# A change to a kernel

A Trainium2 kernel in Tile. Each change is traced through the code before it is run; then its result is given, and at the end why.

## The inputs

From the reference program:

~~~python
D_MODEL = 1024
BATCH = 1
SEQ = 1024
DEPTH = 1
HEAD_DIM = 64
N_ATTN_HEADS = 8
N_GMLP_GROUPS = 8
D_ATTN = N_ATTN_HEADS * HEAD_DIM
D_GMLP = N_GMLP_GROUPS * HEAD_DIM
D_MIX = D_ATTN + D_GMLP
D_IN = 3 * D_ATTN + 2 * D_GMLP
DILATIONS = ((128, 1), (512, 4), (2048, 16))
ROPE_THETA = 500000.0
ROPE_DIM = HEAD_DIM // 4
CHUNK = 128
D_FF = 2816
CONV_WIDTH = 3
D_PLE = 256
LN_EPS = 1e-5
ALPHA = (2.0 * DEPTH) ** 0.25
BETA = (8.0 * DEPTH) ** -0.25
NEG_INF = -1e30
kernel_name = "hybrid_dilated_attn_gmlp_deepnorm_layer"
_first_inputs = setup_inputs
_narrow_inputs = setup_inputs
~~~

The reference program's inputs, by name, type and shape:

~~~text
x: float32 [1, 1024, 1024]
p: float32 [1, 1, 1024, 256]
positions: int32 [1, 1024]
w_in: float32 [1, 1024, 2560]
ln_z_g: float32 [1, 512]
ln_z_b: float32 [1, 512]
w_s: float32 [1, 8, 128, 128]
b_s: float32 [1, 8, 128]
w_o: float32 [1, 1024, 1024]
ln1_g: float32 [1, 1024]
ln1_b: float32 [1, 1024]
w_ff_a: float32 [1, 1024, 2816]
w_ff_b: float32 [1, 1024, 2816]
conv_w: float32 [1, 3, 2816]
conv_b: float32 [1, 2816]
w_ff_down: float32 [1, 2816, 1024]
ln2_g: float32 [1, 1024]
ln2_b: float32 [1, 1024]
w_ple_gate: float32 [1, 1024, 1024]
b_ple_gate: float32 [1, 1024]
w_ple_in: float32 [1, 256, 1024]
ln3_g: float32 [1, 1024]
ln3_b: float32 [1, 1024]
~~~

## The kernel

This version passes the check below. Parts that the changes do not touch are left out, as marked.

~~~python
import collections
import math
from contextlib import ExitStack
import concourse.bass as bass
import concourse.tile as tile
from concourse import mybir
from concourse._compat import with_exitstack
import concourse._compat as _compat
def _warn_once_fixed(msg, *args, **kwargs):
    kwargs.pop("level", None)
    pass
_compat.warn_once_per_call_stack = _warn_once_fixed
_compat.log.warn_once_per_call_stack = _warn_once_fixed
try:
    import concourse.bass as _b
    _b.log.warn_once_per_call_stack = _warn_once_fixed
except Exception:
    pass
F32 = mybir.dt.float32
F32R = mybir.dt.float32r
I32 = mybir.dt.int32
AF = mybir.ActivationFunctionType
OP = mybir.AluOpType
PSUM = bass.MemoryType.PSUM
DRAM = bass.MemoryType.DRAM
S = 1024
DM = 1024
NT = S // 128
KB = DM // 128
H = 8
DH = 64
DFF = 2816
NF = DFF // 128
NG = NF // 2
DPLE = 256
ALPHA = 2.0 ** 0.25
EPS = 1e-5
NEG = -1e30
INV_FREQ = [1.0, 0.1939227432012558, 0.03760603070259094, 0.007292664609849453,
            0.0014142135623842478, 0.00027424818836152554, 5.3182957344688475e-05,
            1.0313385246263351e-05]
MAGIC = 12582912.0
TWO_PI = (6.28125, 0.0019350051879882812, 3.0199159819567e-07)
PI_CLAMP = 3.1415925
@with_exitstack
def hybrid_layer(ctx, tc, x, xT, pT, pos, w_in, ln_z_g, ln_z_b, w_sT, b_sT, w_o,
# ... lines 47 to 49 left out
    PE, ACT, DVE, POOL, SP = nc.tensor, nc.scalar, nc.vector, nc.gpsimd, nc.sync
    ctx.enter_context(tc.manual_schedule())
    consts = ctx.enter_context(tc.tile_pool(name="consts", bufs=1))
    pool = ctx.enter_context(tc.tile_pool(name="pool", bufs=1))
    small = ctx.enter_context(tc.tile_pool(name="small", bufs=2))
    dram = ctx.enter_context(tc.tile_pool(name="dram", bufs=1, space=DRAM))
    def big(shape, dt, name):
        return pool.tile(shape, dt, name=name, tag="L", bufs=3)
    def page(shape, dt, name):
        return pool.tile(shape, dt, name=name, tag="pg", bufs=24)
    def wpage(shape, dt, name):
        return pool.tile(shape, dt, name=name, tag="w", bufs=12)
    def rawpage(shape):
        return pool.tile(shape, F32, name="raw", tag="raw", bufs=2)
    psR = ctx.enter_context(tc.tile_pool(name="psR", bufs=1, space=PSUM, side="right"))
    psL, n_t, n_d = [], [0], [0]
    def psum_left(name):
        close_psum()
        cm = tc.tile_pool(name=name, bufs=2, space=PSUM)
        psL.extend([cm.__enter__(), cm])
    def close_psum():
        if psL:
            psL[1].__exit__(None, None, None)
            psL.clear()
    def ps1(tag):
        if tag == "T":
            tag = ("D1", "B", "B")[n_t[0] % 3]
            n_t[0] += 1
        if tag == "P":
            return psL[0].tile([128, 512], F32, name=tag, tag=tag, bufs=4)
        if tag in ("S", "O"):
            return psL[0].tile([128, 512], F32, name=tag, tag=tag, bufs=2)
        return psR.tile([128, 512], F32, name=tag, tag=tag, bufs=2 if tag == "B" else 1)
    def psA(name):
        return psL[0].tile([128, 1024], F32, name=name, tag="A", bufs=2)
    def psB(name):
        return ps1("B")
    def psD(name):
        n_d[0] += 1
        return ps1(f"D{(n_d[0] + 1) % 2}")
    def copy(eng, dst, src):
        if eng is ACT:
            ACT.activation(dst, src, AF.Copy)
        else:
            eng.tensor_copy(dst, src)
    def split(hi, lo, src, hi_eng=ACT, lo_eng=DVE):
        copy(hi_eng, hi, src)
        lo_eng.tensor_tensor(lo, src, hi.bitcast(F32), OP.subtract)
    def load_w(src, shape, name, hi_eng=ACT, lo_eng=POOL, parts=1, alloc=wpage):
        raw = rawpage(shape)
        hi = alloc(shape, F32R, name + "h")
        lo = alloc(shape, F32R, name + "l")
        n = shape[1] // parts
        for q in range(parts):
            SP.dma_start(raw[:, q * n:(q + 1) * n], src[:, q * n:(q + 1) * n])
        for q in range(parts):
            sl = slice(q * n, (q + 1) * n)
            split(hi[:, sl], lo[:, sl], raw[:, sl], hi_eng, lo_eng)
        return hi, lo
    def mm3(ps, sh, sl, mh, ml, first, last):
        PE.matmul(ps, sh, mh, start=first, stop=False)
        PE.matmul(ps, sh, ml, start=False, stop=False)
        PE.matmul(ps, sl, mh, start=False, stop=last)
    def bcast(dst, vec, n, eng=SP):
        eng.dma_start(dst, bass.AP(tensor=vec.tensor, offset=vec.offset, ap=[[0, 128], [1, n]]))
        return dst
    ctx.callback(close_psum)
    psum_left("psA1")
    ident = consts.tile([128, 128], F32, name="ident")
    mask = consts.tile([128, S], F32, name="mask")
    posi = consts.tile([128, NT], I32, name="posi")
    inv = consts.tile([128, 8], F32, name="inv")
    bs = consts.tile([128, H], F32, name="bs")
    cw = consts.tile([128, NF, 4], F32, name="cw")
    warm = wpage([128, 512], mybir.dt.bfloat16, "warm")
    DVE.memset(warm, 0.0)
    neghalf = consts.tile([128, 1], F32, name="neghalf")
    POOL.memset(neghalf, -0.5)
    negone = consts.tile([128, 2], F32, name="negone")
    POOL.memset(negone, -1.0)
    cos_t = consts.tile([128, NT, 8], F32, name="cos_t")
    sin_t = consts.tile([128, NT, 8], F32, name="sin_t")
    def ln_stats(src, n, eps=EPS):
        nch = n // 512
        st = small.tile([128, 2, 6], F32, name="st", bufs=2)
        for c in range(nch):
            DVE.bn_stats(st[:, c, :], src[:, c * 512:(c + 1) * 512])
        return ln_rs(st[:, 0:nch, :], eps)
    def ln_rs(st, eps):
        mv = small.tile([128, 2], F32, name="mv", bufs=3)
        DVE.bn_aggr(mv, st)
        rs = small.tile([128, 1], F32, name="rs", bufs=3)
        POOL.tensor_scalar(rs, mv[:, 1:2], eps, None, op0=OP.add)
        POOL.tensor_tensor(rs, rs, neghalf, OP.pow)
        return mv, rs
    def ln_dve(dst, src, mv, rs, g_bc, b_bc):
        DVE.scalar_tensor_tensor(dst, src, mv[:, 0:1], g_bc, op0=OP.subtract, op1=OP.mult)
        DVE.scalar_tensor_tensor(dst, dst, rs[:, 0:1], b_bc, op0=OP.mult, op1=OP.add)
    def ln_act_pool(dst, src, mv, rs, g_bc, b_bc):
        nb = small.tile([128, 1], F32, name="nb", bufs=2)
        DVE.scalar_tensor_tensor(nb, mv[:, 0:1], -1.0, rs, op0=OP.mult, op1=OP.mult)
        ACT.activation(dst, src, AF.Identity, bias=nb[:, 0:1], scale=rs[:, 0:1])
        POOL.tensor_tensor(dst, dst, g_bc, OP.mult)
        POOL.tensor_tensor(dst, dst, b_bc, OP.add)
    x1acc_d = dram.tile([NT, 128, DM], F32, name="x1acc_d")
    x1_d = dram.tile([NT, 128, DM], F32, name="x1_d")
    hid_d = dram.tile([NG, 128, 7, 512], F32, name="hid_d")
    xr, xh, xl, wr = {}, {}, {}, {}
    def load_x(kh, th, k):
        kk, c = divmod(k, 2)
        if c == 0:
            xr[kh, th, kk] = page([128, 2, 512], F32, "xr")
        SP.dma_start(xr[kh, th, kk][:, c, :], xT[kh, th, :, k, :])
    def load_win(g, kh, k):
        kk, c = divmod(k, 2)
        if c == 0:
            wr[g, kh, kk] = wpage([128, 2, 512], F32, "wr")
        SP.dma_start(wr[g, kh, kk][:, c, :], w_in[g, 2 * kh + kk, :, c, :])
    def blk4(d, a, b, k):
        return d[a, b, k // 2][:, k % 2, :]
    def split_x(kh, tp):
        h = xh[kh, tp] = page([128, 4, 256], F32R, "xh")
        l = xl[kh, tp] = page([128, 4, 256], F32R, "xl")
        for kk in range(2):
            src = xr[kh, tp // 2, kk][:, :, (tp % 2) * 256:(tp % 2 + 1) * 256]
            split(h[:, 2 * kk:2 * kk + 2], l[:, 2 * kk:2 * kk + 2], src, ACT, POOL)
    def xs(a, k, i):
        return a[k // 4, i // 2][:, k % 4, (i % 2) * 128:(i % 2 + 1) * 128]
    class Loader:
        def __init__(self, srcs, shape, name, lo_eng=POOL):
            self.srcs, self.shape, self.name, self.lo_eng = srcs, shape, name, lo_eng
            self.done = []
        def load(self, n=1):
            for _ in range(n):
                self.done.append(load_w(self.srcs[len(self.done)], self.shape, self.name, lo_eng=self.lo_eng))
        def __getitem__(self, k):
            return self.done[k]
    def group(g, lo_eng=DVE):
        return Loader([w_in[g, s] for s in range(4)], [128, 2, 512], "wi", lo_eng)
    for k in range(4):
        load_win(3, 0, k)
        load_x(0, 0, k)
    for k in range(4):
        load_win(3, 1, k)
        load_x(1, 0, k)
    for k in range(4):
        load_x(0, 1, k)
        load_x(1, 1, k)
        load_win(4, 0, k)
    for k in range(4):
        load_win(4, 1, k)
    gbz = page([128, 2, 512], F32, "gbz")
    bcast(gbz[:, 0, :], ln_z_g, 512)
    bcast(gbz[:, 1, :], ln_z_b, 512)
    SP.dma_start(ident, c_id)
    SP.dma_start(bs, b_sT)
    SP.dma_start(posi, pos)
    bcast(inv, c_inv, 8)
    SP.dma_start(cw, conv)
    SP.dma_start(mask, c_mask)
    wsr = rawpage([128, H, 128])
    SP.dma_start(wsr, w_sT)
    u = big([128, NT, 512], F32, "u")
    znh = big([128, NT, 512], F32R, "znh")
    znl = big([128, NT, 512], F32R, "znl")
    zb = [page([128, 2, 512], F32, "z") for _ in range(4)]
    ch, s3 = [], []
    aop, bop = {}, {}
    def in_quads(k):
        return ([blk4(xr, kh, th, k) for th, kh in ((0, 0), (0, 1), (1, 0), (1, 1))]
                + [blk4(wr, g, kh, k) for kh, g in ((0, 3), (0, 4), (1, 3), (1, 4))])
    def in_add(n):
        if n >= 28:
            return
        p, k = divmod(n, 4)
        a11, a12, a21, a22, b11, b12, b21, b22 = in_quads(k)
        if p == 2 and k % 2 == 0:
            ch.append(page([128, 2, 512], F32, "ch"))
        if p == 4 and k % 2 == 0:
            s3.append(rawpage([128, 2, 512]))
        c = ch[k // 2][:, k % 2, :] if p >= 2 else None
        if p == 2:
            POOL.tensor_tensor(c, a21, a22, OP.add)
            DVE.tensor_tensor(b11, b12, b11, OP.subtract)
        elif p == 3:
            POOL.tensor_tensor(c, c, a11, OP.subtract)
            DVE.tensor_tensor(b11, b22, b11, OP.subtract)
        elif p == 4:
            POOL.tensor_tensor(s3[k // 2][:, k % 2, :], a11, a21, OP.subtract)
            DVE.tensor_tensor(b12, b22, b12, OP.subtract)
        elif p == 5:
            POOL.tensor_tensor(b21, b21, b11, OP.subtract)
        elif p == 6:
            POOL.tensor_tensor(c, a12, c, OP.subtract)
    def in_prep(n):
        if n >= 28:
            return
        p, k = divmod(n, 4)
        a11, a12, a21, a22, b11, b12, b21, b22 = in_quads(k)
        c = ch[k // 2][:, k % 2, :] if p >= 2 else None
        d = s3[k // 2][:, k % 2, :] if p == 4 else None
        A = aop[n] = page([128, 2, 512], F32R, "aop")
        B = bop[n] = (wpage if n % 5 < 2 else page)([128, 2, 512], F32R, "bop")
        split(A[:, 0], A[:, 1], (a11, a12, c, c, d, a22, c)[p])
        split(B[:, 0], B[:, 1], (b11, b21, b11, b11, b12, b21, b22)[p], ACT, DVE if p < 2 else POOL)
    banks = {}
    def in_evac(p, t):
        b = banks[p][t]
        z0, z1, u0, u1 = zb[t // 2][:, t % 2, :], zb[2 + t // 2][:, t % 2, :], u[:, t, :], u[:, 4 + t, :]
        if p == 0:
            copy(ACT, z0, b)
        for q, dst, src in ((1, u0, z0), (2, z1, z0), (3, u1, z0), (3, z0, z1), (4, z1, z0), (4, u1, u1),
                            (5, u1, u1), (6, z0, z0)):
            if p == q:
                DVE.tensor_tensor(dst, src, b, OP.add)
        for q, dst in ((1, u0), (4, z1), (5, u1), (6, z0)):
            if p == q:
                ACT.activation(dst, dst, AF.Gelu)
        if p in (4, 6):
            z_new.append(t if p == 6 else 4 + t)
    z_new, z_prev = [], []
    def z_step():
        if z_prev:
            i, zz, stats = z_prev.pop()
            ln_dve(zz, zz, *stats, gbz[:, 0, :], gbz[:, 1, :])
            split(znh[:, i, :], znl[:, i, :], zz)
        if z_new:
            i = z_new.pop(0)
            zz = zb[i // 2][:, i % 2, :]
            z_prev.append((i, zz, ln_stats(zz, 512)))
    wt = psA("zA")
    for _ in range(10):
        PE.matmul(wt[:, 0:512], warm[:, 0:128], warm, start=True, stop=True)
    for n in range(4):
        in_prep(n)
    WOL = Loader([w_o[4 + k] for k in range(4)], [128, 1024], "wol", POOL)
    for n in range(28):
        p, k = divmod(n, 4)
        if k == 0:
            if p % 2 == 0:
                pa = [psA("zA"), psA("zA")]
                banks[p] = [pa[t // 2][:, (t % 2) * 512:(t % 2 + 1) * 512] for t in range(4)]
            else:
                banks[p] = [psB("zB"), psB("zB"), psD("zD"), psD("zD")]
        A, B = aop.pop(n), bop.pop(n)
        for t in range(4):
            ts = slice(t * 128, (t + 1) * 128)
            mm3(banks[p][t], A[:, 0, ts], A[:, 1, ts], B[:, 0], B[:, 1], k == 0, k == 3)
        if p:
            in_evac(p - 1, k)
        in_add(n + 5)
        in_prep(n + 4)
        if n == 8:
            POOL.affine_select(wsr, wsr, pattern=[[0, H], [1, 128]], compare_op=OP.is_ge, fill=0.0,
                               base=0, channel_multiplier=-1)
            wsh = wpage([128, H, 128], F32R, "wsh")
            wsl = wpage([128, H, 128], F32R, "wsl")
            split(wsh, wsl, wsr)
        if n > 20:
            z_step()
    for t in range(4):
        in_evac(6, t)
    z_step()
    def dense_pair(j, W, pa):
        for k in range(KB):
            mh = W[k // 2][0][:, k % 2, :]
            ml = W[k // 2][1][:, k % 2, :]
            for t in range(2):
                i = 2 * j + t
                mm3(pa[:, t * 512:(t + 1) * 512], xs(xh, k, i), xs(xl, k, i), mh, ml, k == 0, k == KB - 1)
            yield
    def run(gen):
        for _ in gen:
            pass
    def gmlp(ch):
        for g in range(H):
            ps = (psB if g % 2 else psD)("gps")[:, 0:256]
            psv = ps.rearrange("p (c d) -> p c d", c=4)
            cs, gs = slice(4 * ch, 4 * ch + 4), slice(g * 64, (g + 1) * 64)
            mm3(psv, wsh[:, g, :], wsl[:, g, :], znh[:, cs, gs], znl[:, cs, gs], True, True)
            uv = u[:, cs, gs]
            DVE.scalar_tensor_tensor(uv, psv, bs[:, g:g + 1], uv, op0=OP.add, op1=OP.mult)
            yield
    gms = {}
    def gm_T(i):
        gt = psB("gt")
        for k in range(4):
            PE.transpose(gt[:, k * 128:(k + 1) * 128], u[:, i, k * 128:(k + 1) * 128], ident)
        gm = page([128, 2, 512], F32R, "gm")
        split(gm[:, 0, :], gm[:, 1, :], gt)
        gms[i] = gm
    def wo_mm(ps, a, hf, WO):
        cs = slice(hf * 512, (hf + 1) * 512)
        for k in range(4):
            mm3(ps, a(0, k), a(1, k), WO[k][0][:, cs], WO[k][1][:, cs], k == 0, k == 3)
    Wv = group(2)
    Wv.load(1)
    xrs = {}
    def wo_low(i):
        gm = gms.pop(i)
        xr = page([128, DM], F32, "xres")
        ACT.dma_start(xr, x[i * 128:(i + 1) * 128, :])
        for hf in range(2):
            ps = psD("wops")
            wo_mm(ps, lambda hl, k: gm[:, hl, k * 128:(k + 1) * 128], hf, WOL)
            xsl = xr[:, hf * 512:(hf + 1) * 512]
            DVE.scalar_tensor_tensor(xsl, xsl, ALPHA, ps, op0=OP.mult, op1=OP.add)
        for q in list(xrs):
            ACT.dma_start(x1acc_d[q], xrs.pop(q))
        xrs[i] = xr
    run(gmlp(1))
    WOL.load(4)
    gm_T(4)
    gm_T(5)
    wo_order = [4, 5, 6, 7, 0, 1, 2, 3]
    for n, i in enumerate(wo_order):
        if n == 3:
            run(gmlp(0))
            gm_T(0)
            gm_T(1)
        wo_low(i)
        if n < 2 or 3 < n < 6:
            gm_T(wo_order[n + 2])
        if n < 2:
            z_step()
            z_step()
        if n == 4:
            Wv.load(1)
        split_x(n % 2, n // 2)
    Wv.load(2)
    for q in list(xrs):
        ACT.dma_start(x1acc_d[q], xrs.pop(q))
    rp = page([128, 3, NT, 8], F32, "rp")
    posf, ang, nn = rp[:, 0, 0, :], rp[:, 1], rp[:, 2]
    DVE.tensor_copy(posf, posi)
    DVE.tensor_tensor(ang, posf[:, :, None].to_broadcast([128, NT, 8]),
                      inv[:, None, :].to_broadcast([128, NT, 8]), OP.mult)
    for sc in (1024.0, 1.0):
        DVE.tensor_scalar(nn, ang, 1.0 / (2.0 * math.pi * sc), MAGIC, op0=OP.mult, op1=OP.add)
        DVE.tensor_scalar(nn, nn, -MAGIC, None, op0=OP.add)
        for cc in TWO_PI:
            DVE.scalar_tensor_tensor(ang, nn, -cc * sc, ang, op0=OP.mult, op1=OP.add)
    DVE.tensor_scalar(ang, ang, PI_CLAMP, -PI_CLAMP, op0=OP.min, op1=OP.max)
    ACT.activation(sin_t, ang, AF.Sin)
    DVE.tensor_scalar(nn, ang, -1.0, None, op0=OP.mult)
    DVE.tensor_tensor(nn, nn, ang, OP.max)
    DVE.tensor_scalar(nn, nn, -1.0, math.pi / 2, op0=OP.mult, op1=OP.add)
    ACT.activation(cos_t, nn, AF.Sin)
    KE = big([128, 4, S], F32R, "KE")
    KO = big([128, 4, S], F32R, "KO")
    VL = big([128, 4, H, 128], F32R, "VL")
    VP = {}
    def vs(kb):
        if kb < 4:
            return VL[:, kb]
        if kb not in VP:
            VP[kb] = page([128, H, 128], F32R, "VP")
        return VP[kb]
    W = Wv
    Wk = group(1)
    for j in range(4):
        pa = psA("vps")
        run(dense_pair(j, W, pa))
        if j == 1:
            Wk.load(2)
        if j == 3:
            Wk.load(2)
        for t in range(2):
            v = vs(2 * j + t)
            split(v[:, :, 0:64], v[:, :, 64:128], pa[:, t * 512:(t + 1) * 512].rearrange("p (h d) -> p h d", h=H))
    def rope(tok, j):
        tv = tok.rearrange("p a (h d) -> p a h d", h=H)
        cb = cos_t[:, 2 * j:2 * j + 2, None, :].to_broadcast([128, 2, H, 8])
        sb = sin_t[:, 2 * j:2 * j + 2, None, :].to_broadcast([128, 2, H, 8])
        r = page([128, 4, 2, H, 8], F32, "rt")
        x1 = tv[:, :, :, 0:8]
        x2 = tv[:, :, :, 8:16]
        POOL.tensor_tensor(r[:, 0], x1, cb, OP.mult)
        POOL.tensor_tensor(r[:, 1], x2, sb, OP.mult)
        POOL.tensor_tensor(r[:, 2], x2, cb, OP.mult)
        POOL.tensor_tensor(r[:, 3], x1, sb, OP.mult)
        POOL.tensor_tensor(x1, r[:, 0], r[:, 1], OP.subtract)
        POOL.tensor_tensor(x2, r[:, 2], r[:, 3], OP.add)
    def tok_T(tok, t, tag="B"):
        kt = ps1(tag)
        for k in range(4):
            PE.transpose(kt[:, k * 128:(k + 1) * 128], tok[:, t, k * 128:(k + 1) * 128], ident)
        return kt.rearrange("p (a b) -> p a b", a=4)
    def k_post(j, tok, t):
        kt = tok_T(tok, t)
        ts = slice((2 * j + t) * 128, (2 * j + t + 1) * 128)
        copy(ACT, KE[0:64, :, ts], kt[0:64])
        copy(ACT, KO[64:128, :, ts], kt[64:128])
        DVE.tensor_tensor(KE[64:128, :, ts], kt[0:64], KE[0:64, :, ts].bitcast(F32), OP.subtract)
        DVE.tensor_tensor(KO[0:64, :, ts], kt[64:128], KO[64:128, :, ts].bitcast(F32), OP.subtract)
    QE, QO, QL = {}, {}, {}
    def q_post(j, t):
        tok = q_toks[j]
        if t == 0:
            QE[j] = page([128, 4, 256], F32R, "qe")
            QO[j] = page([128, 4, 256], F32R, "qo")
            QL[j] = page([128, 4, 256], F32R, "ql")
        qe, qo, ql = QE[j], QO[j], QL[j]
        kt = tok_T(tok, t, "T")
        ts = slice(t * 128, (t + 1) * 128)
        copy(ACT, qe[0:64, :, ts], kt[0:64])
        copy(ACT, qo[64:128, :, ts], kt[64:128])
        copy(ACT, qo[0:64, :, ts], kt[64:128])
        def rest():
            copy(DVE, qe[64:128, :, ts], kt[0:64])
            DVE.tensor_tensor(ql[0:64, :, ts], kt[0:64], qe[0:64, :, ts].bitcast(F32), OP.subtract)
            DVE.tensor_tensor(ql[64:128, :, ts], kt[64:128], qo[64:128, :, ts].bitcast(F32), OP.subtract)
        return rest
    W = Wk
    Wq = group(0)
    post = None
    for j in range(4):
        pa = psA("kps")
        g = dense_pair(j, W, pa)
        if post is not None:
            for t in range(2):
                for _ in range(5 - 3 * t):
                    next(g)
                k_post(*post, t)
        run(g)
        if j == 1:
            Wq.load(2)
        if j == 3:
            Wq.load(2)
        tok = page([128, 2, 512], F32, "tok")
        ACT.activation(tok.rearrange("p a b -> p (a b)"), pa, AF.Copy)
        rope(tok, j)
        post = (j, tok)
    W = Wq
    q_toks = {}
    def q_dense(j):
        tok = page([128, 2, 512], F32, "tok")
        for t in range(2):
            ps = ps1("O") if j == 1 and t == 1 else ps1("D0")
            i = 2 * j + t
            for k in range(KB):
                mm3(ps, xs(xh, k, i), xs(xl, k, i), W[k // 2][0][:, k % 2, :], W[k // 2][1][:, k % 2, :],
                    k == 0, k == KB - 1)
                if k % 2 == 1 and k < KB - 1:
                    yield
            ACT.activation(tok[:, t, :], ps, AF.Copy, scale=0.125)
            yield
        rope(tok, j)
        q_toks[j] = tok
    pa = psA("qps")
    g = dense_pair(0, W, pa)
    for t in range(2):
        for _ in range(5 - 3 * t):
            next(g)
        k_post(*post, t)
    run(g)
    q_toks[0] = page([128, 2, 512], F32, "tok")
    ACT.activation(q_toks[0].rearrange("p a b -> p (a b)"), pa, AF.Copy, scale=0.125)
    rope(q_toks[0], 0)
    psum_left("psSO")
    WOU = []
    def load_wou():
        for k in range(4):
            raw = rawpage([128, DM])
            hi = wpage([128, DM], F32R, "wouh")
            lo = wpage([128, DM], F32R, "woul")
            WOU.append((hi, lo))
            SP.dma_start(raw, w_o[k])
            if k:
                yield
            for hf in range(2):
                cs = slice(hf * 512, (hf + 1) * 512)
                copy(ACT, hi[:, cs], raw[:, cs])
                yield
                POOL.tensor_tensor(lo[:, cs], raw[:, cs], hi[:, cs].bitcast(F32), OP.subtract)
            if k == 0:
                yield
    unit_state = {}
    mixes = {}
    def unit_PV(I, h, m, pt):
        st = unit_state[I, h]
        if m == 0:
            st["o"] = ps1("O")
        o = st["o"]
        for kb in (2 * m, 2 * m + 1):
            full = kb <= 2 * I
            src = (kb - 2 * m) * 256
            osl = o[:, 0:256] if full else o[:, 128:256]
            wd = 256 if full else 128
            v = vs(kb)[:, h, :]
            for hl in range(2):
                PE.matmul(osl, v, pt[:, hl, src:src + wd], start=kb == 0 and hl == 0,
                          stop=kb == 2 * I + 1 and hl == 1)
    def unit_out(I, h):
        st = unit_state.pop((I, h))
        o = st["o"]
        p, odd = divmod(h, 2)
        if h == 0:
            mixes[I] = wpage([128, 4, 256], F32, "mixf")
        r, r2 = (slice(64, 128), slice(0, 64)) if odd else (slice(0, 64), slice(64, 128))
        ot = small.tile([128, 256], F32, name="ot", bufs=1)
        copy(ACT, ot[r], o[r2, 0:256])
        mix = mixes[I][r, p, :]
        later.append(lambda: DVE.tensor_tensor(mix, o[r, 0:256], ot[r], OP.add))
    x1 = {}
    lnp = []
    def ln1_gen(i, quick):
        xr = x1[i]
        st = small.tile([128, 2, 6], F32, name="st", bufs=2)
        for c in range(2):
            DVE.bn_stats(st[:, c, :], xr[:, c * 512:(c + 1) * 512])
            if not quick:
                yield
        mv = small.tile([128, 2], F32, name="mv", bufs=3)
        DVE.bn_aggr(mv, st)
        rs = small.tile([128, 1], F32, name="rs", bufs=3)
        POOL.tensor_scalar(rs, mv[:, 1:2], EPS, None, op0=OP.add)
        POOL.tensor_tensor(rs, rs, neghalf, OP.pow)
        if quick:
            ln_dve(xr, xr, mv, rs, *lnp)
            SP.dma_start(x1_d[i], xr)
            return
        yield
        nb = small.tile([128, 1], F32, name="nb", bufs=2)
# ... lines 574 to 587 left out
    def advance():
        for g in list(sides):
            if next(g, "end") == "end":
                sides.remove(g)
    mix_hl = {}
    def mix_pages():
        return wpage([128, 4, 256], F32R, "mixh"), wpage([128, 4, 256], F32R, "mixl")
    def early_mix(I):
        mh, ml = mix_hl[I] = mix_pages()
        mf = mixes[I]
        copy(ACT, mh[:, 0:3], mf[:, 0:3])
        later.append(lambda: DVE.tensor_tensor(ml[:, 0:3], mf[:, 0:3], mh[:, 0:3].bitcast(F32), OP.subtract))
    def wo_up(I):
        if not lnp:
            lnp.append(bcast(page([128, DM], F32, "g1"), ln1_g, DM))
            lnp.append(bcast(page([128, DM], F32, "b1"), ln1_b, DM))
        mf = mixes.pop(I)
        mh, ml = mix_hl.pop(I, None) or mix_pages()
        for t in range(2):
            xr = x1[2 * I + t] = page([128, DM], F32, "x1")
            SP.dma_start(xr, x1acc_d[2 * I + t])
        for ps in ((slice(3, 4),) if I == 3 else (slice(0, 2), slice(2, 4))):
            copy(ACT, mh[:, ps], mf[:, ps])
            yield "stop"
            DVE.tensor_tensor(ml[:, ps], mf[:, ps], mh[:, ps].bitcast(F32), OP.subtract)
# ... lines 613 to 627 left out
    def s_chunks(I):
        out = []
        for part in range(2):
            n = (2 * I + part + 1) * 128
            out += [(part, c0, min(512, n - c0), c0 + 512 >= n) for c0 in range(0, n, 512)]
        return out
    def unit_S(I, h, chunk):
# ... lines 635 to 640 left out
        K = KO if odd else KE
        r = slice(64, 128) if odd else slice(0, 64)
        q_lo = QL[I][r, p, ts]
        if part == 0 and c0 == 0:
            st["den"] = small.tile([128, 2], F32, name="den", bufs=5)
            st["nmx"] = small.tile([128, 4], F32, name="nmx", bufs=5)
# ... lines 647 to 668 left out
        def ttr():
            DVE.tensor_tensor_reduce(dst, o, mask[:, m0:m0 + w_], op0=OP.add, op1=OP.min,
                                     accum_out=acc, scale=-1.0, scalar=prev)
        return ttr
    def unit_exp(I, h, part):
        st = unit_state[I, h]
        ACT.activation(st[part], st[part], AF.Exp, bias=st["m", part], scale=-1.0,
                       accum_out=st["den"][:, part:part + 1])
    def unit_norm(I, h):
        st = unit_state[I, h]
        rd = small.tile([128, 2], F32, name="rd", bufs=4)
        POOL.tensor_tensor(rd, st["den"], negone, OP.pow)
        for part in range(2):
            POOL.tensor_scalar(st[part], st[part], rd[:, part:part + 1], 1.0, op0=OP.mult, op1=OP.mult)
    def unit_T(I, h, m):
        st = unit_state[I, h]
        pp = ps1("T")
        blocks = [(0, 2 * m), (1, 2 * m)] + ([(0, 2 * m + 1)] if m < I else []) + [(1, 2 * m + 1)]
        for n, (part, kb) in enumerate(blocks):
            PE.transpose(pp[:, n * 128:(n + 1) * 128], st[part][:, kb * 128:(kb + 1) * 128], ident)
        w_ = len(blocks) * 128
        pt = page([128, 2, 512], F32R, "pt")
        copy(ACT, pt[:, 0, 0:w_], pp[:, 0:w_])
        later.append(lambda: DVE.tensor_tensor(pt[:, 1, 0:w_], pp[:, 0:w_], pt[:, 0, 0:w_].bitcast(F32),
                                               OP.subtract))
        return pt
# ... lines 695 to 699 left out
    def pump(k):
        for _ in range(k):
            while queue:
                r = next(queue[0], "end")
                if r != "end":
                    break
                queue.pop(0)
            if queue and r == "stop":
                return
    def attention(plan):
# ... lines 710 to 713 left out
        def flush(keep):
            while len(pending) > keep:
                a = pending.pop(0)
                unit_PV(*a)
                if a[2] == a[0]:
                    outs.append(a[:2])
        for n in range(-3, len(units)):
            if n in plan:
                plan[n]()
            news = []
            v = s_ptr
            if v < len(units) and v - n <= 3 and sum(pages_of[max(n, 0):v + 1]) <= 6:
                news = [(v, ch) for ch in s_chunks(units[v][0])]
                s_ptr += 1
            banks = units[n][0] + 1 if n >= 0 else 1
            for m in range(banks):
                take = -(-len(news) // (banks - m))
                ttrs = [unit_S(*units[v], ch) for v, ch in news[:take]]
                for f in ttrs + later:
# ... lines 733 to 737 left out
                for v, ch in news[:take]:
                    if ch[3]:
                        due.append((slot + 1, "e", lambda v=v, p=ch[0]: unit_exp(*units[v], p)))
                        if ch[0] == 1:
                            due.append((slot + 2, "n", lambda v=v: unit_norm(*units[v])))
                news = news[take:]
                if n >= 0:
# ... lines 745 to 748 left out
                if posts and slot >= posts[0][0] and posts[0][1] in q_toks:
                    later.append(q_post(*posts.pop(0)[1:]))
                pump(rate[0])
                for o in outs:
# ... lines 753 to 766 left out
    class XOp:
        def __init__(self, alloc):
            self.hl = alloc()
        def dst(self, hl, j):
            cs = slice(j * 128, (j + 1) * 128)
            if len(self.hl) == 1:
                return [(self.hl[0][:, hl, :, cs], slice(0, 4))]
            return [(self.hl[2 * hl + c][:, :, cs], slice(2 * c, 2 * c + 2)) for c in range(2)]
        def mov(self, hl, k):
            if len(self.hl) == 1:
                return self.hl[0][:, hl, k, :]
            return self.hl[2 * hl + k // 2][:, k % 2, :]
    def op_big():
        return [big([128, 2, 4, 512], F32R, "xop")]
    def op_pages(alloc):
        return lambda: [alloc([128, 2, 512], F32R, "xop") for _ in range(4)]
    op_alloc = {"B11": op_big, "B21": op_big, "T2": op_big, "B22": op_pages(wpage),
                "T3": op_pages(page), "T1": op_pages(page), "T4": op_pages(page)}
    xops, tc12, tc34 = {}, {}, {}
    def t_pair(eng, j):
        e, o = x1[2 * j], x1[2 * j + 1]
        t = tc12[j] = page([128, DM], F32, "tc12")
        eng.tensor_tensor(t[:, 0:512], o[:, 0:512], e[:, 0:512], OP.subtract)
        eng.tensor_tensor(t[:, 512:1024], o[:, 512:1024], t[:, 0:512], OP.subtract)
    def t_pair2(eng, j):
        o = x1[2 * j + 1]
        t = tc34[j] = page([128, DM], F32, "tc34")
        eng.tensor_tensor(t[:, 0:512], o[:, 512:1024], o[:, 0:512], OP.subtract)
    def t_pair3(eng, j):
        e, t = x1[2 * j], tc34[j]
        eng.tensor_tensor(t[:, 512:1024], e[:, 512:1024], tc12[j][:, 512:1024], OP.subtract)
    def op_src(op, j):
        if op == "B11":
            return x1[2 * j][:, 0:512]
        if op == "B21":
            return x1[2 * j][:, 512:1024]
        if op == "B22":
            return x1[2 * j + 1][:, 512:1024]
        t = tc12 if op in ("T1", "T2") else tc34
        return t[j][:, 0:512] if op in ("T1", "T3") else t[j][:, 512:1024]
    def op_T(op, j, tag="B", defer=False):
# ... lines 808 to 814 left out
        his, los = xops[op].dst(0, j), xops[op].dst(1, j)
        for hi, sl in his:
            copy(ACT, hi, pv[:, sl])
        def sub():
            for (hi, sl), (lo, _) in zip(his, los):
                DVE.tensor_tensor(lo, pv[:, sl], hi.bitcast(F32), OP.subtract)
        if defer:
            later.append(sub)
        else:
            sub()
    def xt_gen():
        for j in range(2):
            for op in ("B11", "B21"):
                op_T(op, j, tag="S", defer=True)
                yield "stop"
# ... lines 830 to 845 left out
    def at_12():
        pump(20)
        sides.append(wou)
    def at_17():
        while next(wou, "end") != "end":
            pass
        rate[0] = 2
        queue.append(wo_up(0))
    def at_20():
        queue.append(wo_up(1))
    def at_25():
        rate[0] = 1
        queue.append(wo_up(2))
    attention({12: at_12, 17: at_17, 20: at_20, 25: at_25,
               30: lambda: queue.append(xt_gen()), 31: lambda: early_mix(3)})
    pump(100)
    raws = {}
    def load_raw(w, g, e):
        src = w_a if w == 0 else w_b
        r = rawpage([128, DM]) if e == 0 else wpage([128, DM], F32, "wraw")
        SP.dma_start(r, src[2 * g + e])
        raws[w, e] = r
    SEQ = ("A11", "A12", "S2", "S3", "A22", "S1", "S4")
    XOPS = ("B11", "B21", "T2", "T3", "T4", "T1", "B22")
    wops, s24 = {}, {}
    LO, HI = slice(0, 512), slice(512, 1024)
    def prep_s(w, eng):
        r0, r1 = raws[w, 0], raws[w, 1]
        t = s24[w] = page([128, DM], F32, "s24")
        eng.tensor_tensor(r0[:, LO], r0[:, LO], r1[:, LO], OP.subtract)
        eng.tensor_tensor(t[:, LO], r1[:, HI], r0[:, LO], OP.subtract)
    def prep(q, alloc=None, eng=POOL):
# ... lines 878 to 881 left out
        op = SEQ[p]
        alloc = alloc or wpage
        r0, r1 = raws[w, 0], raws.get((w, 1))
        if op == "S2":
# ... lines 886 to 892 left out
        t = alloc([128, 2, 4, 128], F32R, "wop")
        split(t[:, 0].rearrange("p a b -> p (a b)"), t[:, 1].rearrange("p a b -> p (a b)"), src[0][:, src[1]],
              ACT, eng)
        wops[q] = t
# ... lines 897 to 901 left out
    def eo(t, e):
        return t.rearrange("p (j e c) -> p e j c", e=2, c=128)[:, e]
    def blk(t):
        return t.rearrange("p (j c) -> p j c", c=128)
    def product(q, cs=slice(0, 512)):
        g, r = divmod(q, 14)
        p, w = divmod(r, 2)
        tag = ("P", "P") if p % 2 == 0 else (("D0", "D1") if g == 0 or p == 3 else ("B", "B"))
        if cs.start == 0:
            banks[p, w] = ps1(tag[w])
        bank = banks[p, w]
        t, x = wops[q], xops[XOPS[p]]
        if cs.stop == 512:
            del wops[q]
        for k in range(4):
            mm3(bank[:, cs], t[:, 0, k, :], t[:, 1, k, :], x.mov(0, k)[:, cs], x.mov(1, k)[:, cs], k == 0, k == 3)
    def evac(q):
# ... lines 919 to 926 left out
        c0, c1 = ctile[g, w, 0], ctile.get((g, w, 1))
        bank = blk(banks.pop((p, w)))
        if p == 0:
            copy(ACT, eo(c0, 0), bank)
        if p == 2:
            DVE.tensor_tensor(eo(c0, 1), eo(c0, 0), bank, OP.add)
            DVE.tensor_tensor(eo(c0, 0), eo(c0, 0), blk(banks.pop((1, w))), OP.add)
        if p == 3:
            DVE.tensor_tensor(eo(c1, 1), eo(c0, 1), bank, OP.add)
# ... lines 936 to 942 left out
    def conv1(g, e):
        f = 2 * g + e
        c = ctile.pop((g, 0, e))
        t = tt[g, e] = page([128, S], F32, "ht")
        ACT.activation(t, c, AF.Identity, bias=cw[:, f, 3:4], scale=cw[:, f, 2:3])
        DVE.scalar_tensor_tensor(t[:, 1:S], c[:, 0:S - 1], cw[:, f, 1:2], t[:, 1:S], op0=OP.mult, op1=OP.add)
        DVE.scalar_tensor_tensor(t[:, 2:S], c[:, 0:S - 2], cw[:, f, 0:1], t[:, 2:S], op0=OP.mult, op1=OP.add)
    def conv2(g, e):
        ACT.activation(tt[g, e], tt[g, e], AF.Gelu)
    def conv3(g, e):
        POOL.tensor_tensor(tt[g, e], tt[g, e], ctile[g, 1, e], OP.mult)
    def hid_out(g):
        t0, t1 = tt.pop((g, 0)), tt.pop((g, 1))
        c0, c1 = ctile.pop((g, 1, 0)), ctile.pop((g, 1, 1))
        DVE.tensor_tensor(blk(c0[:, LO]), eo(t0, 0), eo(t0, 1), OP.subtract)
        DVE.tensor_tensor(blk(c0[:, HI]), eo(t1, 1), blk(c0[:, LO]), OP.subtract)
# ... lines 959 to 966 left out
    HIDX = {"A11": 0, "A12": 1, "A22": 2, "S3": 3, "S2": 4, "S4": 5, "S1": 6}
# ... lines 968 to 1000 left out
    DSEQ = ("A11", "A12", "S2", "S4", "S3", "S1", "A22")
    wd0, wd1 = [], []
    aops, bops, araw = {}, {}, {}
    def load_wd0(q):
        wd0.append(big([128, 4, DM], F32, "wd0"))
        for g in range(4 * q, min(4 * q + 4, NG)):
            SP.dma_start(wd0[q][:, g % 4, :], w_down[2 * g])
    def load_wd1(n):
        for g in range(len(wd1), min(len(wd1) + n, NG)):
            wd1.append(page([128, DM], F32, "wd1"))
            SP.dma_start(wd1[g], w_down[2 * g + 1])
    def load_x1(n):
        for i in order[len(x1r):len(x1r) + n]:
            x1r.append(i)
            x1[i] = page([128, DM], F32, "x1r")
            SP.dma_start(x1[i], x1_d[i])
# ... lines 1017 to 1019 left out
    def fetch():
        if not starts:
            return
        p, g = starts.pop(0)
        m = min(2, NG - g)
        r = rawpage([128, 2, 512])
        SP.dma_start(r[:, 0:m, :], hid_d[g:g + m].rearrange("g p o n -> p g o n")[:, :, HIDX[DSEQ[p]], :])
        for c in range(m):
            araw[p * NG + g + c] = r
    def prep_down(n):
        if n >= 7 * NG:
            return
        p, g = divmod(n, NG)
        ra = araw.pop(n)[:, g % 2, :]
        A = aops[n] = wpage([128, 2, 512], F32R, "aop")
        split(A[:, 0], A[:, 1], ra, ACT, POOL)
        if g % 2 or g == NG - 1:
            fetch()
# ... lines 1038 to 1041 left out
        if p == 2:
            DVE.tensor_tensor(b11, b12, b11, OP.subtract)
            src = wpage([128, 512], F32, "t2")
            DVE.tensor_tensor(src, b22, b11, OP.subtract)
            DVE.tensor_tensor(b21, b21, src, OP.subtract)
# ... lines 1047 to 1051 left out
        B = bops[n] = wpage([128, 2, 512], F32R, "bop")
        split(B[:, 0], B[:, 1], src)
    swap = {2: lambda: load_wd0(0), 3: lambda: (fetch(), fetch()), 4: lambda: load_wd0(1),
            6: lambda: load_wd0(2), 9: lambda: load_wd1(2), 11: lambda: prep_down(0), 12: lambda: load_wd1(2),
            13: lambda: prep_down(1)}
    first = {1: "T2 3", 2: "B22 0", 3: "T3 0 T3 1", 4: "T3 2 T3 3", 5: "T4 0 T4 1", 6: "T4 2 T4 3",
             7: "T1 0 T1 1", 8: "T1 2 T1 3", 9: "B22 1 B22 2", 10: "B22 3"}
    todo = collections.defaultdict(list)
    LOOK = 5
    for q in range(NG * 14):
# ... lines 1062 to 1069 left out
        if 0 < q < 5:
            t_pair3(POOL, q - 1)
        a = first.get(q, "").split()
        for op, j in zip(a[::2], a[1::2]):
            op_T(op, int(j))
        for f, *a in todo.pop(q, ()):
            f(*a)
        if q + LOOK >= 4:
# ... lines 1078 to 1085 left out
    DEST = [[(0, 0), (0, 1), (1, 1), (1, 0)], [(0, 0)], [(0, 1), (1, 1), (1, 0)], [(0, 1)], [(1, 1), (1, 0)],
# ... lines 1087 to 1089 left out
    def evac_down(e, hf, j, bank):
        d = x1[2 * j + e][:, HI if hf else LO]
        if (e, hf, j) in touched:
            DVE.tensor_tensor(d, d, bank, OP.add)
        else:
            touched.add((e, hf, j))
            DVE.scalar_tensor_tensor(d, d, ALPHA, bank, op0=OP.mult, op1=OP.add)
    def drain(k):
        for _ in range(min(k, len(evq))):
            evac_down(*evq.pop(0))
    def down_product(p, hook=None):
        tags = ("B", "B", "D0", "D1") if p in (1, 3, 5) else ("P",) * 4
        bank = [ps1(t) for t in tags]
        for g in range(NG):
            n = p * NG + g
            A, B = aops.pop(n), bops.pop(n)
# ... lines 1106 to 1108 left out
            if n == 0:
                evac(14 * NG - 1)
            for f, *a in todo.pop(14 * NG + n, ()):
                f(*a)
            prep_down(n + 2)
# ... lines 1114 to 1126 left out
    def load_gate(k):
        graw[k] = page([128, DM], F32, "graw")
        SP.dma_start(graw[k], w_gate[k])
    def split_gate(k):
        if wgh[k // 4] is None:
            wgh[k // 4] = big([128, 4, DM], F32R, "wgh")
        if k == 0:
            wgl0.append(big([128, 4, DM], F32R, "wgl0"))
        hi = wgh[k // 4][:, k % 4, :]
        lo = wgl0[0][:, k, :] if k < 4 else wpage([128, DM], F32R, "wgl")
        split(hi, lo, graw.pop(k), ACT, DVE if k % 2 else POOL)
        wg[k] = (hi, lo)
    plraw, pl = [], []
    def load_ple(k):
        plraw.append(page([128, DM], F32, "plraw"))
        SP.dma_start(plraw[-1], w_ple[k] if k < 2 else pT[k - 2])
    def split_ple():
        hi, lo = page([128, DM], F32R, "plh"), page([128, DM], F32R, "pll")
        split(hi, lo, plraw.pop(0), ACT, POOL)
        pl.append((hi, lo))
    g2 = bcast(page([128, DM], F32, "g2"), ln2_g, DM, SP)
    b2 = bcast(page([128, DM], F32, "b2"), ln2_b, DM, SP)
    x2T = {}
    def x2_T(i, split_banks=False):
# ... lines 1151 to 1159 left out
        if split_banks:
            for c in range(2):
                split(x2h[:, 4 * c:4 * c + 4, :], x2l[:, 4 * c:4 * c + 4, :],
                      pts[c].rearrange("p (a b) -> p a b", a=4))
        else:
            split(x2h, x2l, pt.rearrange("p (a b) -> p a b", a=KB))
        x2T[i] = (x2h, x2l)
    def gate(i, nxt, mid):
        x2h, x2l = x2T.pop(i)
        ts = slice(i * 128, (i + 1) * 128)
        last = nxt is None
        th = page([128, DM], F32, "th")
        pieces = [slice(0, 512), slice(512, 768), slice(768, 1024)] if last else [slice(0, 512), slice(512, 1024)]
        st = small.tile([128, 3, 6], F32, name="st3", bufs=1)
        for n, cs in enumerate(pieces):
# ... lines 1175 to 1191 left out
            DVE.bn_stats(st[:, n, :], t)
        mv, rs = ln_rs(st[:, 0:len(pieces), :], 4.0 * EPS)
        if not last:
            ln_act_pool(th, th, mv, rs, g3, b3)
# ... lines 1196 to 1206 left out
    def ln2(i):
        mv, rs = ln_stats(x1[i], DM)
        return lambda: ln_dve(x1[i], x1[i], mv, rs, g2, b2)
    rests = []
    def hook5(g):
        for k, a, b in ((4, 1, 3), (5, 2, 4), (6, 3, 5), (7, 4, 6), (0, 6, 8), (1, 7, 9), (2, 8, 10), (3, 9, 11)):
            if g == a:
                load_gate(k)
            if g == b:
                split_gate(k)
    def hook6(g):
# ... lines 1218 to 1227 left out
        if g in (2, 4, 6):
            rests.pop()()
        if g == 8:
            x2_T(0, True)
# ... lines 1232 to 1236 left out
    psum_left("psA3")
    g3 = bcast(rawpage([128, DM]), ln3_g, DM)
    b3 = bcast(rawpage([128, DM]), ln3_b, DM)
    for n, i in enumerate(order):
        nxt = order[n + 1] if n + 1 < NT else None
        gate(i, nxt, ln2(order[n + 3]) if n + 3 < NT else None)
def kernel(**inputs):
# ... lines 1244 to 1257 left out
    lay["b_sT"] = a["b_s"][0].T
    lay["w_o"] = a["w_o"][0].reshape(8, 128, DM)
    lay["ln1_g"] = a["ln1_g"][0]
    lay["ln1_b"] = a["ln1_b"][0]
# ... lines 1262 to 1284 left out
    for name, v in lay.items():
        v = np.ascontiguousarray(v)
        arrays[f"in_{name}_dram"] = v
        args[name] = nc.dram_tensor(f"in_{name}_dram", v.shape, mybir.dt.from_np(v.dtype),
                                    kind="ExternalInput").ap()
    args["out"] = nc.dram_tensor("out_0_dram", (S, DM), F32, kind="ExternalOutput").ap()
# ... lines 1291 to 1295 left out
~~~

## The check

Each version is built for the chip and then run in the instruction-level simulator with its race detector on. The run must end, and the outputs must be finite and agree with the reference within bounds. A version can fail by a data race, a semaphore race, a deadlock, NaN or inf, wrong values, a read of memory that it has not written, or a refusal by the build. The simulator fills memory that was never written with NaN and refuses most reads of bytes that still belong to an earlier tile. Tile gives a tile its slot at its first write; tiles of one tag take their slots in the order in which the code first writes them, while other ready work may be reordered; a deadlock over slots is found when the kernel is built.

## Change 1, to the kernel above

~~~diff
--- before.py
+++ after.py
@@ -267,22 +267,32 @@
                 ACT.activation(dst, dst, AF.Gelu)
         if p in (4, 6):
             z_new.append(t if p == 6 else 4 + t)
-    z_new, z_prev = [], []
+    z_new, z_mid, z_lo = [], [], []
     def z_step():
-        if z_prev:
-            i, zz, stats = z_prev.pop()
+        if z_lo:
+            z_lo.pop(0)()
+        if z_mid:
+            i, zz, stats = z_mid.pop(0)
             ln_dve(zz, zz, *stats, gbz[:, 0, :], gbz[:, 1, :])
-            split(znh[:, i, :], znl[:, i, :], zz)
+            copy(ACT, znh[:, i, :], zz)
+            z_lo.append(lambda: DVE.tensor_tensor(znl[:, i, :], zz, znh[:, i, :].bitcast(F32), OP.subtract))
         if z_new:
-            i = z_new.pop(0)
-            zz = zb[i // 2][:, i % 2, :]
-            z_prev.append((i, zz, ln_stats(zz, 512)))
+            j = z_new.pop(0)
+            zj = zb[j // 2][:, j % 2, :]
+            z_mid.append((j, zj, ln_stats(zj, 512)))
     wt = psA("zA")
     for _ in range(10):
         PE.matmul(wt[:, 0:512], warm[:, 0:128], warm, start=True, stop=True)
     for n in range(4):
         in_prep(n)
-    WOL = Loader([w_o[4 + k] for k in range(4)], [128, 1024], "wol", POOL)
+    WOL, wol_raw = [], []
+    def load_wol():
+        wol_raw.append(rawpage([128, DM]))
+        SP.dma_start(wol_raw[-1], w_o[4 + len(WOL) + len(wol_raw) - 1])
+    def split_wol():
+        hi, lo = wpage([128, DM], F32R, "wolh"), wpage([128, DM], F32R, "woll")
+        split(hi, lo, wol_raw.pop(0), ACT, POOL)
+        WOL.append((hi, lo))
     for n in range(28):
         p, k = divmod(n, 4)
         if k == 0:
@@ -307,9 +317,10 @@
             split(wsh, wsl, wsr)
         if n > 20:
             z_step()
-    for t in range(4):
-        in_evac(6, t)
-    z_step()
+        if n in (20, 21, 24, 26):
+            load_wol()
+        if n in (23, 25, 26, 27):
+            split_wol()
     def dense_pair(j, W, pa):
         for k in range(KB):
             mh = W[k // 2][0][:, k % 2, :]
@@ -357,9 +368,12 @@
         for q in list(xrs):
             ACT.dma_start(x1acc_d[q], xrs.pop(q))
         xrs[i] = xr
+    z_step()
+    z_step()
     run(gmlp(1))
-    WOL.load(4)
     gm_T(4)
+    for t in range(4):
+        in_evac(6, t)
     gm_T(5)
     wo_order = [4, 5, 6, 7, 0, 1, 2, 3]
     for n, i in enumerate(wo_order):
@@ -370,7 +384,7 @@
         wo_low(i)
         if n < 2 or 3 < n < 6:
             gm_T(wo_order[n + 2])
-        if n < 2:
+        if n < 3:
             z_step()
             z_step()
         if n == 4:
~~~

### Trace

1. The diff, hunk by hunk.
   - `z_step` gets three stages with lists `z_new`, `z_mid`, `z_lo`. It touches `zb`, `znh`, `znl` and `gbz`, plus the small tiles `st`, `mv` and `rs`. The low half becomes a deferred lambda.
   - `WOL` turns from a `Loader` into a list filled by `load_wol` (tag "raw", SP DMA) and `split_wol` (tag "w", ACT and POOL).
   - In the 28-trip loop, loads run at n = 20, 21, 24, 26 and splits at 23, 25, 26, 27. The trailing `in_evac(6, t)` calls and one `z_step` leave that place.
   - Two `z_step()` calls go before `run(gmlp(1))`, and `WOL.load(4)` goes. `in_evac(6, t)` now stands between `gm_T(4)` and `gm_T(5)`.
   - The z steps in the output loop run for `n < 3` instead of `n < 2`.

2. Do the closures in `z_step` bind the right row? The lambda uses `i` and `zz`, locals of that one call. The later block uses the new names `j` and `zj`, so it does not rebind them. Each call has its own frame. If `z_mid` is empty no lambda is made. The binding is right.

3. Are rows 4..7 finished before `gmlp(1)`? `in_evac(4, k)` runs at n = 20..23 and appends 4, 5, 6, 7. `z_step` runs from n = 21.
   - n=21: statistics of 4.
   - n=22: `ln_dve` and high half of 4; statistics of 5.
   - n=23: low of 4, high of 5, statistics of 6.
   - n=24: low of 5, high of 6, statistics of 7.
   - n=25: low of 6, high of 7.
   - n=26: low of 7.
   
   n=27 and the two added calls find empty lists. `mm3(psv, wsh..., znh[:, cs, gs], znl[:, cs, gs]` with `cs` = 4..8 reads only written rows. The other operand, `u[:, 4..7]`, gets its Gelu from `in_evac(5, k)` at n = 24..27, before the call. `gmlp(1)` has all its inputs.

4. Are rows 0..3 finished before `gmlp(0)`? The four `in_evac(6, t)` calls append 0..3 after `gm_T(4)`. Six steps follow, two each at output trips 0, 1, 2.
   - Step 1: statistics of 0.
   - Step 2: high of 0, statistics of 1.
   - Step 3: low of 0, high of 1, statistics of 2.
   - Step 4: low of 1, high of 2, statistics of 3.
   - Step 5: low of 2, high of 3.
   - Step 6: low of 3.
   
   `if n == 3: run(gmlp(0))` comes at the top of the next trip. Exactly six steps are needed and six are there. With `n < 2` kept, rows would have been missing; the change to `n < 3` closes this.

5. Does moving `in_evac(6, t)` leave its PSUM banks live? p = 6 is even, so `banks[6]` is two "zA" tiles in tag "A" with two slots. Between loop end and the moved evacuation, `gmlp(1)` and `gm_T(4)` use `psB` and `psD`, which are in `psR`. The next `psA` tile is "vps", much later. The banks are not re-allocated in between. `banks[5]` used B and D tags and was evacuated at n = 24..27, before `gmlp` takes those tags. On the arithmetic, `z0` got its p == 3 addition from `z1` earlier, and the p == 6 line adds the bank and then applies Gelu. Those reads are unchanged.

6. Which rows of `w_o` are loaded? `w_o[4 + len(WOL) + len(wol_raw) - 1]` is evaluated after the append.
   - n=20: 4+0+1-1 = 4.
   - n=21: 4+0+2-1 = 5.
   - n=24, after one split: one raw left, append makes two: 4+1+2-1 = 6.
   - n=26, load before split: WOL has 2, raw has 2: 7.
   
   Splits pop from the front, so WOL[0..3] are rows 4..7 in order. `wo_mm` indexes `WO[k][0][:, cs]`, and a list of tuples answers that as the Loader did.

7. Raw slots, two. `wsr` holds one until its split at n = 8. `s3[0]` and `s3[1]` are first written at n = 11 and 13 (`in_add(n + 5)`, n' = 16 and 18), and last read by `in_prep` at n = 13 and 15. Both slots are free by n = 20. The third load at n = 24 waits for the split at 23, and the fourth at 26 for the split at 25. Both are earlier in code, so no cycle arises. `Wv.load(1)` takes its slot after the splits at 26 and 27 at worst.

8. Slots of tag "w", twelve: can the earlier WOL allocation stall for ever? The long holders are `warm` (ends with the warm-up matmuls), eight `wr` pages, `wsh` and `wsl`, and the `bop` tiles with n % 5 < 2.
   - b12 is last read by `in_prep` at n = 12..15; b11 by `in_add` p = 5 at n = 15..18; b21 by `in_prep` p = 5 at n = 16..19; b22 by `in_prep` p = 6 at n = 20..23.
   - `split_wol` at n = 23 follows `in_prep(27)`, so all eight `wr` pages are past their last reader in code.
   - Live at n = 23: `wsh`, `wsl`, bop 25, bop 26, four in all. After the first pair it is six, then at most eight, ten, twelve by n = 27 even if no bop were returned. In fact matmuls 25 and 26 come before the last split.
   
   `Wv.load(1)` then needs two: `wsh`, `wsl` and eight WOL pages make ten, plus two is twelve. The matmuls on bop 25 and 26 depend only on earlier ACT and POOL work. The second `Wv.load(1)`, at n == 4, follows `gmlp(0)`, which ends `wsh` and `wsl`. No cycle is found.

9. Pages, tag "pg", 24. `zb[0]`, `zb[1]` and `gbz` now live one output trip longer. At the loop start: `xr` 8, `gbz` 1, `zb` 2, `gm` 2, total 13. Trip 0 ends at 16 after `xres`, `gm_T(6)` and `split_x`. Trip 1 ends at 18 once the earlier `xres` is stored. Trip 2 peaks at 19, then the last z step frees three before `split_x` takes two. The limit is not approached.

10. Small tiles and operands. At most two sets of statistics overlap: one is read by `ln_dve` before the next `ln_stats` is written. `st` has two slots, `mv` and `rs` three. The new operands are SBUF copies on ACT and `tensor_tensor` on DVE, with `znh` read as F32, the same forms as in `split`. POOL's WOL subtraction touches only SBUF, as the Trainium skill's PSUM page requires of GpSimd. Cross-engine orders, such as DVE's deferred read of `znh` after ACT's write, are tracked tile accesses in program order.

11. Weighing: no missing write, slot cycle or stale index was found. Left-out lines in `attention` and later are not touched by these names as far as printed. The riskiest access is `gmlp(0)` reading `znl[:, 3]`, closed by the sixth step at output trip 2 through `if n < 3:`. Next is the exact fill of twelve "w" slots, closed by the last read of b22 in `in_prep(27)`. The forecast is a pass.

Verdict before the run: it passes the check (chance of passing: 88 in 100).

### Result

The version passed the check.

## Why change 1 passed

A near version read memory that it had not written, or went out of bounds:

~~~text
RuntimeError: Attempt to read data for sbuf tensor znh_151 (id: 36) accessed memory that's uninitialized
~~~

From that version to this one:

~~~diff
--- before.py
+++ after.py
@@ -278,7 +278,7 @@
             z_lo.append(lambda: DVE.tensor_tensor(znl[:, i, :], zz, znh[:, i, :].bitcast(F32), OP.subtract))
         if z_new:
-            i = z_new.pop(0)
-            zz = zb[i // 2][:, i % 2, :]
-            z_mid.append((i, zz, ln_stats(zz, 512)))
+            j = z_new.pop(0)
+            zj = zb[j // 2][:, j % 2, :]
+            z_mid.append((j, zj, ln_stats(zj, 512)))
     wt = psA("zA")
     for _ in range(10):
~~~

The place most likely to break was the deferred low half in `z_step`. The lambda computing `znl[:, i, :]` from `zz` and `znh[:, i, :]` looks up `i` and `zz` only when it runs, in the frame of the call that made it. That is Python's closure rule, visible in the code.

In the near version the same call went on to `i = z_new.pop(0)` and rebound both names. At n = 22 the lambda was made for row 4, then `i` became 5. At n = 23 `z_lo.pop(0)()` runs first, so it read `znh[:, 5, :]` before `copy(ACT, znh[:, i, :], zz)` had written row 5. The message names `znh_151` as uninitialized, which fits. It names neither row nor instruction, so this first read is likely rather than shown. Row 4's `znl` would also have stayed unwritten (not run).

The passing version uses `j` and `zj` for the statistics row. The call that makes the lambda then never rebinds `i` or `zz`, and each call has its own frame. Each low half therefore reads the row whose high half was issued one call earlier.

On a chip. No chip run of this version is shown, and a pass in the simulator leaves that open.

The trace in hindsight. The forecast was right. Step 2 decided it: it asked whether the closures bind the right row and closed that on the new names `j` and `zj`. The near version's message settles that doubt.

Step 9 is false in "the last z step frees three". `zb[0]` is last read in step 4 (low half of row 1, output trip 1), and `gbz` in step 5 (`ln_dve` of row 3). The sixth step frees only `zb[1]`. Hence "Trip 1 ends at 18" should be 17, and "Trip 2 peaks at 19" should be 18, both under 24.

Step 8 is false in "depend only on earlier ACT and POOL work": `in_prep` splits A with the default `lo_eng=DVE`, so those matmuls also wait on DVE. That DVE work is earlier in the code too, so step 8's finding of no cycle stands.

The other counts hold on recount. No step rested on left-out lines for its finding.

To carry over. When a change defers work in a lambda, check whether any name it captures is assigned again later in the same call, because the lambda reads the name's value when it runs.
